# A change to a kernel

A Trainium2 kernel in raw Bass for eight cores. Each change is traced through the code before it is run; then its result is given, and at the end why.

## The inputs

From the reference program:

~~~python
D_MODEL = 1024
BATCH = 1
SEQ = 256
DEPTH = 2
CHUNK = 64
N_MIXERS = 2
EPS = 1e-6
NEG_INF = -1e30
SG_BLOCK = 128
SG_GROUPS = 8
SG_HALF = 3 * D_MODEL
SG_GROUP_DIM = SG_HALF // SG_GROUPS
ATT_HEADS = 16
ATT_KV_HEADS = 4
ATT_HEAD_DIM = 64
ATT_GROUP = ATT_HEADS // ATT_KV_HEADS
WINDOW = 128
W_CHUNKS = WINDOW // CHUNK
BAND = W_CHUNKS * CHUNK
REL_BUCKETS = 32
REL_MAX_DIST = 128
PEER_HEADS = 8
PEER_NKEYS = 128
PEER_EXPERTS = PEER_NKEYS * PEER_NKEYS
PEER_TOPK = 16
PEER_DK = 256
PEER_DK_HALF = PEER_DK // 2
PEER_TOKEN_BLOCK = 128
N_A_LAYERS = (DEPTH + 1) // 2
N_B_LAYERS = DEPTH // 2
kernel_name = "hybrid_gmlp_swa_sink_peer"
_drawn_inputs = setup_inputs
def setup_inputs(seed: int = 0) -> dict:
    key = jax.random.key(seed)
    ks = iter(jax.random.split(key, 32))
    def nrm(shape, scale):
        return jax.random.normal(next(ks), shape, jnp.float32) * scale
    D = D_MODEL
    qkv_w = (ATT_HEADS + 2 * ATT_KV_HEADS) * ATT_HEAD_DIM
    return {
        "x": nrm((BATCH, SEQ, D), 1.0),
        "rel_bias": nrm((REL_BUCKETS, ATT_HEADS), 0.5),
        "norm_mix_g": 1.0 + nrm((DEPTH, D), 0.02),
        "norm_ffn_g": 1.0 + nrm((DEPTH, D), 0.02),
        "norm_out_g": 1.0 + nrm((D,), 0.02),
        "sg_w_in": nrm((N_A_LAYERS, D, 2 * SG_HALF), D ** -0.5),
        "sg_b_in": nrm((N_A_LAYERS, 2 * SG_HALF), 0.02),
        "sg_ln_g": 1.0 + nrm((N_A_LAYERS, SG_HALF), 0.02),
        "sg_ln_b": nrm((N_A_LAYERS, SG_HALF), 0.02),
        "sg_w_s": nrm((N_A_LAYERS, SG_GROUPS, SG_BLOCK, SG_BLOCK), SG_BLOCK ** -0.5),
        "sg_b_s": 1.0 + nrm((N_A_LAYERS, SG_GROUPS, SG_BLOCK), 0.02),
        "sg_w_out": nrm((N_A_LAYERS, SG_HALF, D), SG_HALF ** -0.5),
        "sg_b_out": nrm((N_A_LAYERS, D), 0.02),
        "att_w_qkv": nrm((N_B_LAYERS, D, qkv_w), D ** -0.5),
        "att_b_qkv": nrm((N_B_LAYERS, qkv_w), 0.02),
        "att_sinks": nrm((N_B_LAYERS, ATT_HEADS), 0.5),
        "att_w_o": nrm((N_B_LAYERS, ATT_HEADS * ATT_HEAD_DIM, D), (ATT_HEADS * ATT_HEAD_DIM) ** -0.5),
        "att_b_o": nrm((N_B_LAYERS, D), 0.02),
        "peer_w_query": nrm((DEPTH, D, PEER_HEADS * PEER_DK), D ** -0.5),
        "peer_b_query": nrm((DEPTH, PEER_HEADS * PEER_DK), 0.02),
        "peer_sub_keys": nrm((DEPTH, PEER_HEADS, 2, PEER_NKEYS, PEER_DK_HALF), PEER_DK_HALF ** -0.5),
        "peer_u": nrm((DEPTH, PEER_EXPERTS, D), D ** -0.5),
        "peer_v": nrm((DEPTH, PEER_EXPERTS, D), PEER_TOPK ** -0.5),
    }
def setup_inputs(seed=0):
    import zlib
    import numpy as np
    out = dict(_drawn_inputs(seed))
    spreads = {}
    factors = {'norm_ffn_g': 7.975,
     'norm_out_g': 23.535,
     'sg_ln_g': 9.944,
     'sg_ln_b': 10.501,
     'sg_b_s': 8.764,
     'att_b_qkv': 17.845,
     'att_sinks': 23.055,
     'att_b_o': 15.491,
     'peer_b_query': 8.075,
     'sg_b_out': 4.469,
     'rel_bias': 4.946}
    for name, (base, spread) in spreads.items():
        noise = np.random.default_rng([zlib.crc32(name.encode()), seed]).standard_normal(out[name].shape)
        drawn = base * np.exp(spread * noise) if base else spread * noise
        out[name] = __import__('jax').numpy.asarray(drawn.astype(out[name].dtype))
    for name, factor in factors.items():
        out[name] = (out[name] * factor).astype(out[name].dtype)
    return out
~~~

## The kernel

This version passes the check below. Parts that the changes do not touch are left out, as marked.

~~~python
from contextlib import ExitStack
import concourse.bass as bass
from concourse import mybir
F32 = mybir.dt.float32
F32R = mybir.dt.float32r
U32 = mybir.dt.uint32
ACT = mybir.ActivationFunctionType
ALU = mybir.AluOpType
AX = mybir.AxisListType
CORES = 8
P = 128
D = 1024
T = 256
CHUNK = 64
OWN = CHUNK
COPIES = P // OWN
DC = D // P
HALF = 512
HALVES = D // HALF
HALF_BLOCKS = HALF // P
SG = 3072
# ... lines 22 to 31 left out
HEAD_DIM = 64
KV_HEADS = 4
BUCKETS = 32
PEER_HEADS = 8
KEYS = 128
EXPERTS = KEYS * KEYS
TOPK = 16
# ... lines 39 to 41 left out
DONE = 16
PER_GROUP = 4
AT_V = 0
AT_U = AT_V + PER_GROUP * V_GROUPS
AT_OUT = AT_U + PER_GROUP * V_GROUPS
AT_Q = [AT_OUT + SG // P, 0]
PER_HEAD = 2
HEAD_COLS = 2 * P
AT_AQ = AT_Q[0] + PER_HEAD * PEER_HEADS
AT_KV = AT_AQ + DC
AT_WO = AT_KV + PER_GROUP
# ... lines 53 to 59 stand in the diff
EXT_AFTER = 3
# ... lines 61 to 63 left out
DIAGS = 4
GB = 3
SCORED = 4
# ... lines 67 to 69 left out
QUARTER = D // COPIES
SLOTS = [PEER_HEADS * TOPK, PEER_HEADS * TOPK // COPIES]
# ... lines 72 to 74 left out
AQ_COLS = D // COPIES
PAIRS = AQ_COLS // P
LOGITS = COPIES * PAIRS
OWN_CHUNKS = DC // 2
# ... lines 79 to 83 left out
QUERY_AT = {2: 1, 3: 6, 4: 11, 5: 16, 6: 21, 7: 33}
# ... lines 85 to 93 stand in the diff
    def __init__(self, eng, sem):
        self.eng, self.sem, self.n = eng, sem, 0
    def add(self, ins):
        ins.then_inc(self.sem, 1)
        self.n += 1
    def wait(self, but=0):
        self.eng.wait_ge(self.sem, self.n - but)
    def link(self, ins):
        self.add(ins)
        self.wait()
def build(nc, a, out):
    with ExitStack() as ctx:
        def sem(name):
            return ctx.enter_context(nc.semaphore(name))
# ... lines 108 to 115 left out
        def take(name, shape, dtype=F32):
            t = at(name, shape, dtype, cursor[0])
            cursor[0] += size(shape)
            return t
# ... lines 120 to 130 left out
        KB = 1024
        raw = take("raw", [P, RAW, D])
        x = take("x_sb", [P, D])
        h = take("h_sb", [P, D])
        gain = take("gain", [P, D])
        ident = take("ident", [P, P])
        token_sum = take("token_sum", [P, P])
# ... lines 138 to 140 left out
        q_bias = take("q_bias", [P, 2, 2 * PEER_HEADS])
        iota = take("iota", [P, TOPK])
        ones = take("ones", [P, 1])
        eps = take("eps", [P, 1])
        diag = take("diag", [P, DIAGS, P])
        bias_hl = take("bias_hl", [2 * BIAS_ROWS, HALF], F32R)
        expert = take("expert", [P, PEER_HEADS * TOPK], U32)
        expert_uv = take("expert_uv", [P, SPLIT, 2], U32)
        gate = take("gate", [P, PEER_HEADS * TOPK])
        gate_sum = take("gate_sum", [P, PEER_HEADS])
        dot = take("dot", [P, SLOTS[0]])
        act_v = take("act_v", [P, SLOTS[0]])
        ssq = take("ssq", [P, 6, HALVES])
        ssum = take("ssum", [P, 6])
        std = take("std", [P, 6])
        rstd = take("rstd", [P, 6])
        rstd_own = take("rstd_own", [P, 1])
# ... lines 158 to 166 left out
        bs = take("bs", [P, SG_GROUPS])
# ... lines 168 to 174 stand in the diff
        hT, kv_bias, out_bias_q, gain_q = within(
            h0, h0 + 11 * KB, ("hT", [P, DC, P], F32), ("kv_bias", [P, HALF], F32), ("out_bias_q", [P, QUARTER], F32),
# ... lines 177 to 179 left out
        keys, = within(w0, w0 + 8 * KB, ("keys", [P, 2 * PEER_HEADS, KEYS], F32))
# ... lines 181 to 185 left out
        work, cand, rest, spare, top_v, top_i, cand_v, cand_i, cand_ij, idx_ab, copies, aq_bias = within(
# ... lines 187 to 193 left out
        scores, q_sb, qT, mask = within(g0, g0 + 9 * KB, ("scores", [P, SCORED, 2, KEYS], F32), ("q_sb", [P, 2, HEAD_COLS], F32),
# ... lines 195 to 206 left out
        kv_sb, kT, aq_sb, aqT, probs, probsT = within(
            e0, e0 + 16 * KB, ("kv_sb", [P, HALF], F32), ("kT", [P, 2, P], F32), ("aq_sb", [P, AQ_COLS], F32),
            ("aqT", [P, PAIRS, P], F32), ("probs", [P, LOGITS, P], F32), ("probsT", [P, LOGITS, P], F32))
        attT, xq, xg = within(e1 - 8 * KB, e1, ("attT", [P, DC, OWN], F32), ("xq", [P, QUARTER], F32),
                              ("xg", [P, QUARTER], F32))
        top, neg_top, total, sink_e = (take(n, [P, LOGITS]) for n in ("top", "neg_top", "total", "sink_e"))
# ... lines 213 to 229 stand in the diff
        (ident_in, token_sum_in, gain_in, bias_rows_in, const_in, ws_rows_in, ws_in, keys_in,
         att_bias_in, att_rows_in, y_out) = (
            sem(n) for n in (
# ... lines 233 to 267 left out
        def _(sp):
            sp.dma_start(x[:], a["x_win"]).then_inc(x_in[0], DONE)
# ... lines 270 to 276 stand in the diff
                            bias_rows_in, DONE)
                    sp.dma_start(token_sum[:], a["token_sum"]).then_inc(token_sum_in, DONE)
                held = n - RAW
                if AT_U <= held < SPLITS:
# ... lines 281 to 292 stand in the diff
        @block.gpsimd
        def _(pool):
# ... lines 295 to 306 left out
            def gather(layer, s):
# ... lines 308 to 314 left out
                if s >= UV:
                    pool.wait_ge(slot_done, n - UV + 1)
                elif layer == 1 and n % UV == UV - 1:
                    pool.wait_ge(own_mm, HALVES)
                pool.indirect_dma_start(uv[:, n % UV, :], None, a[f"experts{layer}"], bass.IndirectOffsetOnAxis(
                    expert[:, s:s + 1], 0), bounds_check=EXPERTS - 1, oob_is_err=False).then_inc(uv_in[n % UV], DONE)
            pool.memset(ones[:], 1.0).then_inc(consts_set, 1)
            pool.memset(eps[:], EPS).then_inc(consts_set, 1)
# ... lines 323 to 329 stand in the diff
            pool.dma_start(ws_rows[:], a["ws_rows"]).then_inc(ws_rows_in, DONE)
            pool.dma_start(gain[:], a["ffn0"].partition_broadcast(P)).then_inc(gain_in, DONE)
# ... lines 332 to 337 left out
            pool.dma_start(keys[:], a["keys"][0]).then_inc(keys_in, DONE)
            pool.wait_ge(x_added, HALVES)
            for to, name in ((copies, "copies"), (aq_bias, "aq_bias"), (out_bias_q, "out_bias_q"), (kv_bias, "kv_bias"),
                             (gain_q, "gain_q")):
                pool.dma_start(to[:], a[name]).then_inc(att_rows_in, DONE)
            for to, name in ((att_bias, "rel_bias"), (mask, "mask")):
                pool.dma_start(to[:], a[name]).then_inc(att_bias_in, DONE)
# ... lines 345 to 352 stand in the diff
        @block.scalar
        def _(act):
            def split_hi(n):
                if n >= SPLITS:
                    return
                act.wait_ge(raw_in[n % RAW], DONE * (n // RAW + 1))
# ... lines 359 to 361 left out
            def norm_stats(k, n_added):
                for half in range(HALVES):
                    act.wait_ge(x_added, n_added + half + 1)
                    nc.scalar.activation(h[:, half_cut(half)], x[:, half_cut(half)], ACT.Square,
                                         accum_out=ssq[:, k, half:half + 1]).then_inc(ssq_done, 1)
            def norm_root(k, n_sum):
                act.wait_ge(ssum_done, n_sum)
                nc.scalar.activation(std[:, k:k + 1], ssum[:, k:k + 1], ACT.Sqrt, scale=1.0 / D,
                                     bias=eps[:]).then_inc(std_done, 1)
# ... lines 371 to 387 left out
            def query_scored(u):
                act.wait_ge(score_mm, u + 1)
                if u >= SCORED:
                    act.wait_ge(unit_done, u - SCORED + 1)
                nc.scalar.activation(scores[:, u % SCORED, :, :].rearrange("p m n -> p (m n)"),
                                     ps[:, u % 2, 0:2 * KEYS], ACT.Copy).then_inc(score_done, 1)
# ... lines 394 to 457 left out
            for i in range(PER_GROUP * V_GROUPS):
# ... lines 459 to 470 left out
                if i == 11:
                    act.wait_ge(v_rstd_done, 1)
                    nc.scalar.activation(v_ext[:], v_ext[:], ACT.Identity, scale=v_rstd[:, 1:2],
                                         bias=ext_shift[:]).then_inc(v_hat_done, 1)
# ... lines 475 to 483 left out
            norm_root(N_FFN0, 2)
            nc.scalar.preload_act_table(ACT.Exp)
            query_out(0)
            query_turned(0)
            query_scored(0)
            query_out(1)
            query_turned(1)
            query_scored(1)
            gate_exp(0, 0)
# ... lines 493 to 498 left out
            nc.scalar.activation(aqT[:].rearrange("p i t -> p (i t)"), ps[:, 7, 0:AQ_COLS], ACT.Copy).then_inc(
# ... lines 500 to 511 stand in the diff
                nc.scalar.activation(probsT[:, e * PAIRS:(e + 1) * PAIRS, :].rearrange("p j t -> p (j t)"),
                                     ps[:, (4, 6)[e], :], ACT.Copy).then_inc(probsT_done, 1)
            act.wait_ge(pv_mm, 1)
            nc.scalar.activation(attT[:, 0:4, :].rearrange("p m t -> p (m t)"), ps[:, 5, 0:4 * OWN],
                                 ACT.Copy).then_inc(attT_done, 1)
# ... lines 517 to 523 stand in the diff
                act.wait_ge(pe_done, AT_Q[1] + OWN_CHUNKS * (u + 1))
                if u >= 2:
                    act.wait_ge(qT_mm, PEER_HEADS + u - 1)
                nc.scalar.activation(q_sb[:, u % 2, :], ps[:, (5, 0)[u % 2], 0:HEAD_COLS], ACT.Copy).then_inc(q_done, 1)
            def own_query_scored(u):
                act.wait_ge(score_mm, PEER_HEADS + u + 1)
                nc.scalar.activation(scores[:, u, :, :].rearrange("p m n -> p (m n)"), ps[:, 2, u % 2 * 2 * KEYS:(u % 2 + 1) * 2 * KEYS],
                                     ACT.Copy).then_inc(score_done, 1)
            def own_h(half):
                act.wait_ge(own_mm, half + 1)
                nc.scalar.activation(h[:, half_cut(half)], ps[:, ACC + half, :], ACT.Copy,
                                     scale=rstd[:, N_FFN1:N_FFN1 + 1]).then_inc(h_done, 1)
            own_query_out(0)
            own_query_scored(0)
            act.wait_ge(rstd_done, N_FFN1 + 1)
            for half in range(HALVES):
                own_h(half)
            own_query_out(1)
            own_query_scored(1)
            gate_exp(1, 0)
            experts(1)
            nc.scalar.preload_act_table(ACT.Sqrt)
            act.wait_ge(slot_done, sum(SLOTS))
# ... lines 547 to 553 stand in the diff
            seq = Count(dve, dve_seq)
            def split_lo(n):
# ... lines 556 to 558 left out
                nc.vector.tensor_tensor(w_lo[:, n % RING, :], raw[:, n % RAW, :], w_hi[:, n % RING, :].bitcast(F32),
                                        ALU.subtract).then_inc(lo_done, 1)
# ... lines 561 to 609 left out
            def find_indices(k0, k1, among=TOPK):
                seq.wait()
                shape = [P, 2, k1 - k0, among]
                to = work[:, :, k0:k1, 0:among]
                seq.link(nc.vector.tensor_tensor(
                    to, cand_ij[:, :, k0:k1].unsqueeze(3).broadcast_to(shape),
                    iota[:, 0:among].unsqueeze(1).unsqueeze(1).broadcast_to(shape), ALU.is_equal))
                seq.add(nc.vector.tensor_tensor(to, to, top_i[:, :, 0:among].unsqueeze(2).broadcast_to(shape), ALU.mult))
# ... lines 618 to 632 stand in the diff
                        seq.wait(but=1)
                        seq.add(nc.vector.max_index(top_i[:, p, 0:8], top_v[:, p, 0:8], s_of[p]))
                    if known:
# ... lines 636 to 642 stand in the diff
                            grid.rearrange("p (i j) -> p i j", j=8), top_v[:, 0, 0:8].unsqueeze(2).broadcast_to([P, 8, 8]),
# ... lines 644 to 677 left out
                else:
                    seq.link(find_experts(u, 8 if known else 0, TOPK))
                    nc.vector.scalar_tensor_tensor(
                        expert_uv[:], expert[:, SLOTS[layer] - SPLIT:SLOTS[layer]].unsqueeze(2).broadcast_to([P, SPLIT, 2]),
                        2.0, iota[:, 0:2].unsqueeze(1).broadcast_to([P, SPLIT, 2]), ALU.mult, ALU.add).then_inc(unit_done, 1)
            def unit_gate(layer, u):
# ... lines 684 to 699 stand in the diff
                    if s >= SLOTS[layer] - SPLIT:
                        dve.wait_ge(last_u_in[s - SLOTS[layer] + SPLIT], DONE * (layer + 1))
                    else:
                        dve.wait_ge(uv_in[r], DONE * lap)
                    if s0 + s:
# ... lines 705 to 712 stand in the diff
                            if s == at_slot + OWN_TURNED:
# ... lines 714 to 719 left out
                    if layer == 0 and s == BIAS_MASK_AT:
# ... lines 721 to 727 stand in the diff
            dve.wait_ge(ssq_done, HALVES)
            nc.vector.tensor_tensor(ssum[:, N_WIN:N_WIN + 1], ssq[:, N_WIN, 0:1], ssq[:, N_WIN, 1:2],
# ... lines 730 to 753 left out
            for c in range(DC):
                at_col = c % HALF_BLOCKS * P + c // HALF_BLOCKS * EXT
                ins = nc.vector.scalar_tensor_tensor(hT_ext[:, c, :], ps[:, 2, at_col:at_col + EXT], gain_cols[:, 0, c:c + 1],
# ... lines 757 to 841 left out
            for half in range(HALVES):
                nc.vector.scalar_tensor_tensor(h[:, half_cut(half)], x[:, half_cut(half)], rstd[:, N_FFN0:N_FFN0 + 1],
                                               gain[:, half_cut(half)], ALU.mult, ALU.mult).then_inc(h_done, 1)
# ... lines 845 to 848 left out
            evict_hT(N_MIX1, 6)
            norm_rstd(N_MIX1, 3)
# ... lines 851 to 883 stand in the diff
                gain_cols[:, N_FFN1 - N_FFN0 + 1, :].rearrange("p (j c) -> p c j", c=PAIRS).unsqueeze(3).broadcast_to(
                    [P, PAIRS, COPIES, OWN]), ALU.mult).then_inc(hT_done, 1)
            dve.wait_ge(gain_in, 2 * DONE)
            nc.vector.tensor_tensor(xg[:], xq[:], gain[:, 0:QUARTER], ALU.mult).then_inc(xg_done, 1)
            norm_rstd(N_FFN1, 0)
            rstd_on_diagonal(N_FFN1)
            def own_query_turned(u):
                dve.wait_ge(qT_mm, PEER_HEADS + u + 1)
                if u >= 2:
# ... lines 893 to 899 stand in the diff
            for part in range(UNIT_PARTS):
                unit_part(1, 0, part)
# ... lines 902 to 908 left out
        def _(pe):
            def three(to, l_hi, l_lo, r_hi, r_lo, start, stop):
                nc.tensor.matmul(to, l_hi, r_hi, start=start, stop=False)
                nc.tensor.matmul(to, l_hi, r_lo, start=False, stop=False)
                return nc.tensor.matmul(to, l_lo, r_hi, start=False, stop=stop)
            def add_bias(to, row, start=False):
# ... lines 915 to 921 stand in the diff
                    c = 2 * q + i
# ... lines 923 to 948 left out
            def quarters(n, bank, l, start, stop):
                chunk_in(n)
                for j in range(COPIES):
                    mm = nc.tensor.matmul(ps[j * OWN:(j + 1) * OWN, bank, 0:QUARTER], l,
                                          raw[:, n % RAW, j * QUARTER:(j + 1) * QUARTER], start=start, stop=stop,
                                          skip_group_check=True)
                mm.then_inc(pe_done, 1)
# ... lines 956 to 965 left out
            def turn(bank, of):
                for m in range(of.shape[1] // P):
                    mm = nc.tensor.matmul(ps[:, bank, m * P:(m + 1) * P], of[:, m * P:(m + 1) * P], rstd_diag[:],
                                          start=True, stop=True, skip_group_check=True)
                mm.then_inc(qT_mm, 1)
            def query_turn(u):
# ... lines 972 to 976 left out
                turn(4 + u % 2, q_sb[:, u % 2, 0:HEAD_COLS])
            def query_score(u):
                pe.wait_ge(qT_done, 2 * (u + 1))
                if u == 0:
                    pe.wait_ge(keys_in, DONE)
                if u >= 2:
                    pe.wait_ge(score_done, u - 1)
                for m in range(2):
                    mm = nc.tensor.matmul(ps[:, u % 2, m * KEYS:(m + 1) * KEYS], qT[:, u % 2, m, :],
                                          keys[:, 2 * u + m, :], start=True, stop=True, skip_group_check=True)
                mm.then_inc(score_mm, 1)
            def query1():
                def products(u):
                    if u >= 2:
                        pe.wait_ge(q_done, PEER_HEADS + u - 1)
                    for c in range(DC):
# ... lines 993 to 995 left out
                        for j in range(COPIES):
                            at_col = c % 2 * HALF + j * HEAD_COLS
                            mm = nc.tensor.matmul(ps[j * OWN:(j + 1) * OWN, (5, 0)[u % 2], 0:HEAD_COLS],
                                                  own_hT[:, c % PAIRS, c // PAIRS, :],
                                                  raw[:, n % RAW, at_col:at_col + HEAD_COLS], start=c == 0, stop=c == DC - 1,
                                                  skip_group_check=True)
                        if c % 2:
                            mm.then_inc(pe_done, 1)
# ... lines 1004 to 1016 stand in the diff
                        pe.wait_ge(score_done, PEER_HEADS + u - 1)
                    for m in range(2):
                        for g in range(COPIES):
                            rows = slice(g * OWN, (g + 1) * OWN)
                            at_col = (u % 2 * 2 + m) * KEYS
                            mm = nc.tensor.matmul(ps[rows, 2, at_col:at_col + KEYS], qT[:, u % 2, m, rows],
                                                  keys[:, 2 * (UNITS[1] * g + u) + m, :], start=True, stop=True,
                                                  skip_group_check=True)
                    mm.then_inc(score_mm, 1)
                def whole(half):
                    pe.wait_ge(xg_done, 1)
# ... lines 1028 to 1038 stand in the diff
                turn_own(1)
                score_own(1)
                return products, turn_own, score_own
            def experts(layer):
                s0 = SLOT0[layer]
                for s in range(SLOTS[layer]):
# ... lines 1045 to 1055 left out
                    else:
                        for j in range(COPIES):
                            mm = nc.tensor.matmul(ps[j * OWN:(j + 1) * OWN, OWN_ACC, 0:QUARTER], diag[:, at_diag, 0:OWN],
# ... lines 1059 to 1064 stand in the diff
                            if 0 <= after < DC // A_SLOT:
                                for c in range(A_SLOT * after, A_SLOT * (after + 1)):
# ... lines 1067 to 1206 left out
            for c in range(4, DC):
                query_product(1, c)
# ... lines 1209 to 1225 stand in the diff
                at_col = c % 2 * HALF + piece * (HALF // 2)
                return nc.tensor.matmul(ps[:, bank, 0:HALF // 2], hT[:, c, :], raw[:, n % RAW, at_col:at_col + HALF // 2],
# ... lines 1228 to 1237 left out
            for c in range(DC):
# ... lines 1239 to 1246 left out
                if c == 3:
                    pe.wait_ge(aqT_done, 1)
                    pe.wait_ge(kT_done, 1)
                    for e in range(2):
                        half_rows = slice(HEAD_DIM * e, HEAD_DIM * (e + 1))
# ... lines 1252 to 1266 stand in the diff
                pe.wait_ge(probsT_done, e + 1)
                by_parity = probsT[:, e * PAIRS:(e + 1) * PAIRS, :].rearrange(
                    "p (g i) (b t) -> p b i g t", i=2, t=OWN)[:, :, i]
                for b in range(2):
                    mm = nc.tensor.matmul(
                        ps[HEAD_DIM * b:HEAD_DIM * (b + 1), (5, 7)[kv // 2], 2 * (kv % 2) * OWN:2 * (kv % 2 + 1) * OWN],
                        kv_sb[:, 2 * P + kv * HEAD_DIM:2 * P + (kv + 1) * HEAD_DIM], by_parity[:, b, :, :],
                        start=True, stop=True, skip_group_check=True)
# ... lines 1275 to 1281 stand in the diff
            mm.then_inc(tr_done, 1)
            pe.wait_ge(hT_done, HT_AFTER[N_FFN1])
# ... lines 1284 to 1290 stand in the diff
    import numpy as np
# ... lines 1292 to 1295 left out
def window(core):
    import numpy as np
    c, twin = divmod(core, 2)
# ... lines 1299 to 1304 left out
def kernel(**inputs):
# ... lines 1306 to 1319 left out
    stream = np.concatenate([
# ... lines 1321 to 1324 left out
        axis=0)
# ... lines 1326 to 1332 stand in the diff
        "gain_q": np.repeat(w["norm_out_g"].reshape(COPIES, QUARTER), OWN, axis=0),
# ... lines 1334 to 1342 left out
        "iota": np.tile(np.arange(TOPK, dtype=np.float32), (P, 1)),
# ... lines 1344 to 1356 left out
    for core in range(CORES):
        c, own, before, twin = window(core)
# ... lines 1359 to 1374 left out
        mine = {
# ... lines 1376 to 1379 left out
            "ws_rows": np.concatenate([ws, ws_ext.reshape(SG_GROUPS, EXT, P)], axis=1).transpose(2, 0, 1),
# ... lines 1381 to 1387 stand in the diff
    nc = bacc.Bacc("TRN2", target_bir_lowering=False, num_devices=1)
# ... lines 1389 to 1394 left out
~~~

## The check

Each version is built for the chip and then run in the instruction-level simulator with its race detector on. The run must end, and the outputs must be finite and agree with the reference within bounds. A version can fail by a data race, a semaphore race, a deadlock, NaN or inf, wrong values, a read of memory that it has not written, or a refusal by the build. The simulator fills memory that was never written with NaN and refuses most reads of bytes that still belong to an earlier tile.

## Change 1, to the kernel above

~~~diff
--- before.py
+++ after.py
@@ -53,7 +53,8 @@
 AT_Q[1] = AT_WO + DC
 CHUNKS = AT_Q[1] + PER_HEAD * PEER_HEADS
 SPLITS = AT_Q[0]
-HELD_BACK = AT_AQ + DC // 2
+HELD_BACK = AT_AQ
+HELD_PAIRS = (CHUNKS - HELD_BACK) // 2
 RAW = 18
 RING = 5
 AHEAD = 4
@@ -85,9 +86,10 @@
 A_SLOT = 2
 Q_OUT, Q_TURN, Q_TURNED, Q_SCORE, Q_SCORED = 4, 5, 6, 7, 8
 BIAS_MASK_AT = 8
+BIAS_MM_AT = 56
 OWN_QUERY_AT = {2: 1, 3: 7}
 OWN_OUT, OWN_TURN, OWN_TURNED, OWN_SCORE, OWN_SCORED = 1, 2, 3, 4, 5
-CONSTS = 4
+CONSTS = 5
 ATT_ROWS = 5
 N_WIN, N_EXT, N_FFN0, N_MIX1, N_FFN1, N_OUT = range(6)
 class Count:
@@ -168,7 +170,9 @@
         row_sum = take("row_sum", [P, SG_GROUPS])
         att_bias = take("att_bias", [P, LOGITS, P])
         sink = take("sink", [P, LOGITS])
-        idle = take("idle", [P, 1])
+        role = take("role", [P, 2])
+        held_at = take("held_at", [P, HELD_PAIRS])
+        held_row = take("held_row", [P, HELD_PAIRS], U32)
         h0 = region(11 * KB)
         hT_hi, hT_lo, hT_ext = within(h0, h0 + 11 * KB, ("hT_hi", [P, DC, P], F32R), ("hT_lo", [P, DC, P], F32R),
                                       ("hT_ext", [P, DC, EXT], F32))
@@ -213,17 +217,21 @@
         assert cursor[0] <= nc.sbuf_usable_end, (cursor[0], nc.sbuf_usable_end)
         ps = ctx.enter_context(nc.psum_tensor("ps", [P, 8, HALF], F32))
         ACC = 6
-        OWN_ACC = 3
+        OWN_ACC = 1
+        SUMS = 3
         def half_cut(half):
             return slice(half * HALF, (half + 1) * HALF)
         own_hT = hT[:, 0:PAIRS, :].rearrange("p c (j t) -> p c j t", t=OWN)
         yq = h[:, half_cut(1)]
+        idle, active = role[:, 0:1], role[:, 1:2]
         raw_in = [sem(f"raw_in{s}") for s in range(RAW)]
         uv_in = [sem(f"uv_in{s}") for s in range(UV)]
         gb_in = [sem(f"gb_in{s}") for s in range(GB)]
         last_u_in = [sem(f"last_u_in{s}") for s in range(SPLIT)]
         keys1_in = sem("keys1_in")
         tail_set = sem("tail_set")
+        held_row_done = sem("held_row_done")
+        held_in = [sem(f"held_in{s}") for s in range(RAW // 2)]
         x_in = [sem("x_in_win"), sem("x_in_ext")]
         gain_cols_in, xT_done, ext_ssq_done, ext_diag_done, ext_sum_mm, bcast_mm = (
             sem(n) for n in ("gain_cols_in", "xT_done", "ext_ssq_done", "ext_diag_done", "ext_sum_mm", "bcast_mm"))
@@ -270,7 +278,7 @@
             sp.dma_start(ident[:], a["ident"]).then_inc(ident_in, DONE)
             sp.dma_start(gain_cols[:], a["gain_cols"]).then_inc(gain_cols_in, DONE)
             sp.dma_start(x_ext[:], a["x_ext"]).then_inc(x_in[1], DONE)
-            for n in range(CHUNKS):
+            for n in range(HELD_BACK):
                 if n == AHEAD:
                     for copy in range(2):
                         sp.dma_start(bias_rows[copy * BIAS_ROWS:(copy + 1) * BIAS_ROWS, :], a["bias_rows"]).then_inc(
@@ -281,12 +289,10 @@
                     sp.wait_ge(lo_done, held + 1)
                 elif held >= 0:
                     sp.wait_ge(pe_done, held + 1)
-                if n == HELD_BACK:
-                    sp.wait_ge(slot_done, SLOTS[0] - 4)
-                if n == AT_Q[1] + OWN_CHUNKS:
-                    sp.wait_ge(score_mm, PEER_HEADS)
-                    sp.dma_start(keys[:], a["keys"][1]).then_inc(keys1_in, DONE)
                 sp.dma_start(raw[:, n % RAW, :], a["stream"][n]).then_inc(raw_in[n % RAW], DONE)
+            sp.wait_ge(score_mm, PEER_HEADS)
+            sp.wait_ge(pe_done, AT_WO)
+            sp.dma_start(keys[:], a["keys"][1]).then_inc(keys1_in, DONE)
             sp.wait_ge(y_done, 1)
             sp.dma_start(out, yq).then_inc(y_out, DONE)
             sp.wait_ge(y_out, DONE)
@@ -323,7 +329,7 @@
             pool.memset(tail[:], 0.0).then_inc(tail_set, 1)
             pool.wait_ge(tail_set, 1)
             pool.wait_ge(hi_done, LOADS_AFTER)
-            for to, name in ((iota, "iota"), (idle, "idle"), (sink, "sink"), (q_bias, "q_bias")):
+            for to, name in ((iota, "iota"), (role, "role"), (held_at, "held_at"), (sink, "sink"), (q_bias, "q_bias")):
                 pool.dma_start(to[:], a[name]).then_inc(const_in, DONE)
             for to, name in ((ws, "ws"), (ws_ext, "ws_ext"), (bs, "bs")):
                 pool.dma_start(to[:], a[name]).then_inc(ws_in, DONE)
@@ -345,8 +351,17 @@
             for s in range(SLOTS[0] - SPLIT):
                 gather(0, s)
             gather_halves(0)
-            pool.wait_ge(dot_done, SLOTS[0])
-            pool.dma_start(gain[:, 0:QUARTER], a["ffn1_q"]).then_inc(gain_in, DONE)
+            pool.wait_ge(held_row_done, 1)
+            for k in range(HELD_PAIRS):
+                n = HELD_BACK + 2 * k
+                pool.wait_ge(pe_done, n + 2 - RAW)
+                pool.indirect_dma_start(raw[:, n % RAW:n % RAW + 2, :].rearrange("p a d -> p (a d)"), None, a["held"],
+                                        bass.IndirectOffsetOnAxis(held_row[:, k:k + 1], 0),
+                                        bounds_check=HELD_PAIRS * P - 1, oob_is_err=False).then_inc(
+                    held_in[n % RAW // 2], DONE)
+                if k == RAW // 2 - 1:
+                    pool.wait_ge(dot_done, SLOTS[0])
+                    pool.dma_start(gain[:, 0:QUARTER], a["ffn1_q"]).then_inc(gain_in, DONE)
             for s in range(SLOTS[1] - SPLIT):
                 gather(1, s)
             gather_halves(1)
@@ -500,12 +515,15 @@
                 aqT_done, 1)
             act.wait_ge(kT_mm, 1)
             nc.scalar.activation(kT[:].rearrange("p i k -> p (i k)"), ps[:, 6, 0:2 * P], ACT.Copy).then_inc(kT_done, 1)
-            act.wait_ge(neg_top_done, 1)
-            for j in range(LOGITS):
-                nc.scalar.activation(probs[:, j, :], ps[:, 2 + j // PAIRS, j % PAIRS * P:(j % PAIRS + 1) * P], ACT.Exp,
-                                     bias=neg_top[:, j:j + 1], accum_out=total[:, j:j + 1]).then_inc(prob_exp, 1)
-            act.wait_ge(sink_sum, 1)
-            nc.scalar.activation(sink_e[:], sink_e[:], ACT.Exp).then_inc(prob_exp, 1)
+            for e in range(2):
+                act.wait_ge(neg_top_done, e + 1)
+                for i in range(PAIRS):
+                    j = e * PAIRS + i
+                    nc.scalar.activation(probs[:, j, :], ps[:, 2 + e, i * P:(i + 1) * P], ACT.Exp,
+                                         bias=neg_top[:, j:j + 1], accum_out=total[:, j:j + 1]).then_inc(prob_exp, 1)
+                act.wait_ge(sink_sum, e + 1)
+                some = slice(e * PAIRS, (e + 1) * PAIRS)
+                nc.scalar.activation(sink_e[:, some], sink_e[:, some], ACT.Exp).then_inc(prob_exp, 1)
             nc.scalar.preload_act_table(ACT.Sqrt)
             for e in range(2):
                 act.wait_ge(probsT_mm, e + 1)
@@ -517,7 +535,7 @@
             act.wait_ge(xq_done, 1)
             nc.scalar.activation(aq_sb[:], xq[:], ACT.Square, accum_out=ssq[:, N_FFN1, 0:1]).then_inc(xq_ssq_done, 1)
             act.wait_ge(ssq_mm, 1)
-            nc.scalar.activation(std[:, N_FFN1:N_FFN1 + 1], ps[:, 1, 0:1], ACT.Sqrt, scale=1.0 / D,
+            nc.scalar.activation(std[:, N_FFN1:N_FFN1 + 1], ps[:, SUMS, 0:1], ACT.Sqrt, scale=1.0 / D,
                                  bias=eps[:]).then_inc(std_done, 1)
             nc.scalar.preload_act_table(ACT.Exp)
             def own_query_out(u):
@@ -547,7 +565,7 @@
             nc.scalar.activation(h[:, half_cut(0)], ps[:, OWN_ACC, 0:QUARTER], ACT.Square,
                                  accum_out=ssq[:, N_OUT, 0:1]).then_inc(out_ssq_done, 1)
             act.wait_ge(ssq_mm, 2)
-            nc.scalar.activation(std[:, N_OUT:N_OUT + 1], ps[:, 1, 0:1], ACT.Sqrt, scale=1.0 / D,
+            nc.scalar.activation(std[:, N_OUT:N_OUT + 1], ps[:, SUMS, 0:1], ACT.Sqrt, scale=1.0 / D,
                                  bias=eps[:]).then_inc(std_done, 1)
         @block.vector
         def _(dve):
@@ -618,15 +636,20 @@
             def find_experts(u, k0, k1, among=TOPK):
                 seq.wait()
                 seq.link(nc.vector.tensor_reduce(idx_ab[:, :, k0:k1], work[:, :, k0:k1, 0:among], AX.X, ALU.add))
-                seq.link(nc.vector.tensor_scalar(idx_ab[:, 1, k0:k1], idx_ab[:, 1, k0:k1], idle[:], None, ALU.add))
+                seq.link(nc.vector.tensor_scalar(idx_ab[:, 1, k0:k1], idx_ab[:, 1, k0:k1], idle, None, ALU.add))
                 return nc.vector.scalar_tensor_tensor(expert[:, u * TOPK + k0:u * TOPK + k1], idx_ab[:, 0, k0:k1],
                                                       float(KEYS), idx_ab[:, 1, k0:k1], ALU.mult, ALU.add)
             def unit_part(layer, u, part):
                 s_of = [scores[:, u % SCORED, p, :] for p in range(2)]
+                if u == 0 and part == 0:
+                    s_of = [ps[:, (0, 2)[layer], p * KEYS:(p + 1) * KEYS] for p in range(2)]
                 known = 1 if u == 0 else 0
                 seq.wait()
                 if part == 0:
-                    dve.wait_ge(score_done, layer * PEER_HEADS + u + 1)
+                    if u == 0:
+                        dve.wait_ge(score_mm, layer * PEER_HEADS + 1)
+                    else:
+                        dve.wait_ge(score_done, layer * PEER_HEADS + u + 1)
                     for p in range(2):
                         seq.add(nc.vector.max(top_v[:, p, 0:8], s_of[p]))
                     for p in range(2):
@@ -636,7 +659,7 @@
                         seq.wait()
                         seq.link(nc.vector.scalar_tensor_tensor(idx_ab[:, 0, 0:1], top_i[:, 0, 0:1], float(KEYS),
                                                                 top_i[:, 1, 0:1], ALU.mult, ALU.add))
-                        nc.vector.tensor_scalar(expert[:, 0:1], idx_ab[:, 0, 0:1], idle[:], None,
+                        nc.vector.tensor_scalar(expert[:, 0:1], idx_ab[:, 0, 0:1], idle, None,
                                                 ALU.add).then_inc(first_done, 1)
                         grid = rest[:, 0:64]
                         seq.link(nc.vector.tensor_tensor(
@@ -684,16 +707,10 @@
                 dve.wait_ge(exp_done, UNIT0[layer] + u + 1)
                 seq.link(nc.vector.reciprocal(gate_sum[:, u:u + 1], gate_sum[:, u:u + 1]))
                 part = gate[:, u * TOPK:(u + 1) * TOPK]
-                seq.link(nc.vector.tensor_scalar(part, part, gate_sum[:, u:u + 1], None, ALU.mult))
+                seq.link(nc.vector.tensor_scalar(part, part, gate_sum[:, u:u + 1], active, ALU.mult, ALU.mult))
             def experts(layer):
                 s0 = SLOT0[layer]
                 cols, spread = ((P, ident[:]), (OWN, token_sum[:, 0:OWN]))[layer]
-                def place(s):
-                    dve.wait_ge(gelu_done, s0 + s + 1)
-                    if s0 + s >= DIAGS:
-                        dve.wait_ge(slot_done, s0 + s - DIAGS + 1)
-                    nc.vector.tensor_scalar(diag[:, (s0 + s) % DIAGS, 0:cols], spread, act_v[:, s:s + 1],
-                                            gate[:, s:s + 1], ALU.mult, ALU.mult).then_inc(diag_done, 1)
                 unit_gate(layer, 0)
                 for s in range(SLOTS[layer]):
                     r, lap = slot_place(layer, s)
@@ -705,8 +722,6 @@
                         dve.wait_ge(dot_done, s0 + s)
                     nc.vector.tensor_tensor_reduce(gain[:], uv[:, r, 0:D], h[:], 1.0, 0.0, ALU.mult, ALU.add,
                                                    dot[:, s:s + 1]).then_inc(dot_done, 1)
-                    if s:
-                        place(s - 1)
                     u, i = divmod(s, TOPK)
                     if layer == 1:
                         for v, at_slot in OWN_QUERY_AT.items():
@@ -721,7 +736,12 @@
                         dve.wait_ge(att_bias_in, 2 * DONE)
                         nc.vector.tensor_tensor(att_bias[:], att_bias[:], mask[:].unsqueeze(1).broadcast_to(
                             [P, LOGITS, P]), ALU.add).then_inc(mask_added, 1)
-                place(SLOTS[layer] - 1)
+                        nc.vector.tensor_copy(held_row[:], held_at[:]).then_inc(held_row_done, 1)
+                    dve.wait_ge(gelu_done, s0 + s + 1)
+                    if s0 + s >= DIAGS:
+                        dve.wait_ge(slot_done, s0 + s - DIAGS + 1)
+                    nc.vector.tensor_scalar(diag[:, (s0 + s) % DIAGS, 0:cols], spread, act_v[:, s:s + 1],
+                                            gate[:, s:s + 1], ALU.mult, ALU.mult).then_inc(diag_done, 1)
             dve.wait_ge(x_in[0], DONE)
             nc.vector.tensor_tensor_reduce(h[:, half_cut(1)], x[:, half_cut(1)], x[:, half_cut(1)], 1.0, 0.0, ALU.mult,
                                            ALU.add, ssq[:, N_WIN, 1:2]).then_inc(ssq_done, 1)
@@ -851,33 +871,36 @@
             dve.wait_ge(att_rows_in, ATT_ROWS * DONE)
             seq.add(nc.vector.tensor_scalar(aq_bias[:], aq_bias[:], HEAD_DIM ** -0.5, None, ALU.mult))
             dve.wait_ge(rstd_mm, 1)
-            seq.link(nc.vector.tensor_scalar(rstd_own[:], ps[:, 1, 0:1], HEAD_DIM ** -0.5, None, ALU.mult))
+            seq.link(nc.vector.tensor_scalar(rstd_own[:], ps[:, 6, 2 * P:2 * P + 1], HEAD_DIM ** -0.5, None, ALU.mult))
             nc.vector.scalar_tensor_tensor(aq_sb[:], ps[:, 5, 0:QUARTER], rstd_own[:], aq_bias[:], ALU.mult,
                                            ALU.add).then_inc(aq_done, 1)
             k_cut, v_cut = slice(0, HALF // 2), slice(HALF // 2, HALF)
             dve.wait_ge(k_mm, 1)
             nc.vector.scalar_tensor_tensor(kv_sb[:, k_cut], ps[:, 4, 0:HALF // 2], rstd[:, N_MIX1:N_MIX1 + 1],
                                            kv_bias[:, k_cut], ALU.mult, ALU.add).then_inc(k_done, 1)
-            dve.wait_ge(logit_mm, 1)
-            seq.link(nc.vector.tensor_reduce(top[:].rearrange("p (e i) -> p e i", e=2),
-                                             ps[:, 2:4, :].rearrange("p e (i k) -> p e i k", k=P), AX.X, ALU.max))
-            seq.link(nc.vector.tensor_tensor(top[:], top[:], sink[:], ALU.max))
-            nc.vector.tensor_scalar(neg_top[:], top[:], -1.0, None, ALU.mult).then_inc(neg_top_done, 1)
-            nc.vector.tensor_tensor(sink_e[:], sink[:], top[:], ALU.subtract).then_inc(sink_sum, 1)
+            halves_of = [slice(e * PAIRS, (e + 1) * PAIRS) for e in range(2)]
+            for e, some in enumerate(halves_of):
+                dve.wait_ge(logit_mm, e + 1)
+                seq.link(nc.vector.tensor_reduce(top[:, some], ps[:, 2 + e, :].rearrange("p (i k) -> p i k", k=P), AX.X,
+                                                 ALU.max))
+                seq.link(nc.vector.tensor_tensor(top[:, some], top[:, some], sink[:, some], ALU.max))
+                nc.vector.tensor_scalar(neg_top[:, some], top[:, some], -1.0, None, ALU.mult).then_inc(neg_top_done, 1)
+                nc.vector.tensor_tensor(sink_e[:, some], sink[:, some], top[:, some], ALU.subtract).then_inc(sink_sum, 1)
             dve.wait_ge(pe_done, AT_WO)
             nc.vector.scalar_tensor_tensor(kv_sb[:, v_cut], ps[:, 0, 0:HALF // 2], rstd[:, N_MIX1:N_MIX1 + 1],
                                            kv_bias[:, v_cut], ALU.mult, ALU.add).then_inc(v_done, 1)
-            dve.wait_ge(prob_exp, LOGITS + 1)
-            seq.link(nc.vector.tensor_tensor(total[:], total[:], sink_e[:], ALU.add))
-            seq.link(nc.vector.reciprocal(total[:], total[:]))
-            for j in range(LOGITS):
-                nc.vector.tensor_scalar(probs[:, j, :], probs[:, j, :], total[:, j:j + 1], None, ALU.mult).then_inc(
-                    probs_done, 1)
+            for e, some in enumerate(halves_of):
+                dve.wait_ge(prob_exp, (PAIRS + 1) * (e + 1))
+                seq.link(nc.vector.tensor_tensor(total[:, some], total[:, some], sink_e[:, some], ALU.add))
+                seq.link(nc.vector.reciprocal(total[:, some], total[:, some]))
+                for j in range(e * PAIRS, (e + 1) * PAIRS):
+                    nc.vector.tensor_scalar(probs[:, j, :], probs[:, j, :], total[:, j:j + 1], None, ALU.mult).then_inc(
+                        probs_done, 1)
             dve.wait_ge(pv_mm, 1)
             nc.vector.tensor_copy(attT[:, 4:8, :].rearrange("p m t -> p (m t)"), ps[:, 7, 0:4 * OWN]).then_inc(
                 attT_done, 1)
             dve.wait_ge(pe_done, AT_Q[1])
-            nc.vector.tensor_tensor(xq[:], ps[:, 3, 0:QUARTER], out_bias_q[:], ALU.add).then_inc(xq_done, 1)
+            nc.vector.tensor_tensor(xq[:], ps[:, OWN_ACC, 0:QUARTER], out_bias_q[:], ALU.add).then_inc(xq_done, 1)
             dve.wait_ge(tr_done, 8)
             nc.vector.tensor_tensor(
                 own_hT, ps[:, 0, 0:PAIRS * P].rearrange("p (c j t) -> p c j t", c=PAIRS, t=OWN),
@@ -893,7 +916,7 @@
                     dve.wait_ge(score_mm, PEER_HEADS + u - 1)
                 nc.vector.tensor_tensor(
                     qT[:, u % 2, :, :].rearrange("p m (g t) -> p m g t", t=OWN),
-                    ps[:, (4, 1)[u % 2], 0:2 * P].rearrange("p (m g t) -> p m g t", m=2, t=OWN),
+                    ps[:, (4, 3)[u % 2], 0:2 * P].rearrange("p (m g t) -> p m g t", m=2, t=OWN),
                     q_bias[:, 1, :].rearrange("p (g u m) -> p u m g", u=UNITS[1], m=2)[:, u].unsqueeze(3).broadcast_to(
                         [P, 2, COPIES, OWN]), ALU.add).then_inc(qT_done, 1)
             own_query_turned(0)
@@ -915,7 +938,10 @@
                 select = own_sum_r[0:2 * BIAS_ROWS, row:row + 1].broadcast_to([2 * BIAS_ROWS, P])
                 return nc.tensor.matmul(to, select, bias_hl[:], start=start, stop=not start)
             def chunk_in(n):
-                pe.wait_ge(raw_in[n % RAW], DONE * (n // RAW + 1))
+                if n >= HELD_BACK:
+                    pe.wait_ge(held_in[n % RAW // 2], DONE * ((n - HELD_BACK) // RAW + 1))
+                else:
+                    pe.wait_ge(raw_in[n % RAW], DONE * (n // RAW + 1))
             def win_products(n, q, bank):
                 pe.wait_ge(lo_done, n + 1)
                 for i in range(2):
@@ -1004,13 +1030,13 @@
                         if u == 0 and c == 1:
                             pe.wait_ge(token_sum_in, DONE)
                             pe.wait_ge(xq_ssq_done, 1)
-                            nc.tensor.matmul(ps[:, 1, 0:1], token_sum[:], ssq[:, N_FFN1, 0:1], start=True, stop=True,
+                            nc.tensor.matmul(ps[:, SUMS, 0:1], token_sum[:], ssq[:, N_FFN1, 0:1], start=True, stop=True,
                                              skip_group_check=True).then_inc(ssq_mm, 1)
                 def turn_own(u):
                     pe.wait_ge(q_done, PEER_HEADS + u + 1)
                     if u >= 2:
                         pe.wait_ge(qT_done, 2 * PEER_HEADS + u - 1)
-                    turn((4, 1)[u % 2], q_sb[:, u % 2, :])
+                    turn((4, 3)[u % 2], q_sb[:, u % 2, :])
                 def score_own(u):
                     pe.wait_ge(qT_done, 2 * PEER_HEADS + u + 1)
                     if u >= 2:
@@ -1028,11 +1054,11 @@
                     nc.tensor.matmul(ps[:, ACC + half, :], copies[:, half, :], xg[:], start=True,
                                      stop=True).then_inc(own_mm, 1)
                 products(0)
-                nc.tensor.matmul(ps[:, OWN_ACC, 0:QUARTER], ident[:], xq[:], start=True, stop=False, skip_group_check=True)
                 pe.wait_ge(diag_rstd_done, 3)
                 turn_own(0)
                 pe.wait_ge(keys1_in, DONE)
                 score_own(0)
+                nc.tensor.matmul(ps[:, OWN_ACC, 0:QUARTER], ident[:], xq[:], start=True, stop=False, skip_group_check=True)
                 whole(0)
                 whole(1)
                 products(1)
@@ -1059,6 +1085,11 @@
                                                   uv[:, r, D + j * QUARTER:D + (j + 1) * QUARTER], start=False, stop=last,
                                                   skip_group_check=True)
                     mm.then_inc(slot_done, 1)
+                    if layer == 0 and s == BIAS_MM_AT:
+                        pe.wait_ge(mask_added, 1)
+                        for e in range(2):
+                            nc.tensor.matmul(ps[:, 2 + e, :], ident[:], att_bias[:, e * PAIRS:(e + 1) * PAIRS, :], start=True,
+                                             stop=False, skip_group_check=True)
                     if layer == 0:
                         for u, at_slot in QUERY_AT.items():
                             after = s - at_slot
@@ -1209,17 +1240,13 @@
             query_turn(1)
             query_score(1)
             experts(0)
-            pe.wait_ge(mask_added, 1)
-            for e in range(2):
-                nc.tensor.matmul(ps[:, 2 + e, :], ident[:], att_bias[:, e * PAIRS:(e + 1) * PAIRS, :], start=True, stop=False,
-                                 skip_group_check=True)
             transposes(x, x_added, HALVES)
             pe.wait_ge(hT_done, HT_AFTER[N_MIX1])
             for c in range(DC):
                 quarters(AT_AQ + c, 5, hT[:, c, 0:OWN], c == 0, c == DC - 1)
             pe.wait_ge(rstd_done, N_MIX1 + 1)
             pe.wait_ge(att_rows_in, ATT_ROWS * DONE)
-            nc.tensor.matmul(ps[:, 1, 0:1], copies[:, 0, :], rstd[:, N_MIX1:N_MIX1 + 1], start=True,
+            nc.tensor.matmul(ps[:, 6, 2 * P:2 * P + 1], copies[:, 0, :], rstd[:, N_MIX1:N_MIX1 + 1], start=True,
                              stop=True).then_inc(rstd_mm, 1)
             def key_value(c, piece, bank):
                 n = AT_KV + c // 2
@@ -1252,15 +1279,15 @@
                         for i in range(PAIRS):
                             mm = nc.tensor.matmul(ps[:, 2 + e, i * P:(i + 1) * P], aqT[half_rows, i, :],
                                                   kT[half_rows, i % 2, :], start=False, stop=True, skip_group_check=True)
-                    mm.then_inc(logit_mm, 1)
+                        mm.then_inc(logit_mm, 1)
+            for j in range(COPIES):
+                nc.tensor.matmul(ps[j * OWN:(j + 1) * OWN, OWN_ACC, 0:QUARTER], ident[:, 0:OWN],
+                                 x[:, j * QUARTER:(j + 1) * QUARTER], start=True, stop=False, skip_group_check=True)
             for j in range(LOGITS):
                 pe.wait_ge(probs_done, j + 1)
                 mm = nc.tensor.transpose(ps[:, (4, 6)[j // PAIRS], j % PAIRS * P:(j % PAIRS + 1) * P], probs[:, j, :], ident[:])
                 if j % PAIRS == PAIRS - 1:
                     mm.then_inc(probsT_mm, 1)
-            for j in range(COPIES):
-                nc.tensor.matmul(ps[j * OWN:(j + 1) * OWN, 3, 0:QUARTER], ident[:, 0:OWN],
-                                 x[:, j * QUARTER:(j + 1) * QUARTER], start=True, stop=False, skip_group_check=True)
             pe.wait_ge(v_done, 1)
             for kv in (0, 2, 1, 3):
                 e, i = kv % 2, kv // 2
@@ -1275,7 +1302,7 @@
             mm.then_inc(pv_mm, 1)
             pe.wait_ge(attT_done, 2)
             for m in range(DC):
-                quarters(AT_WO + m, 3, attT[:, m, :], False, m == DC - 1)
+                quarters(AT_WO + m, OWN_ACC, attT[:, m, :], False, m == DC - 1)
             pe.wait_ge(xq_done, 1)
             for i in range(PAIRS):
                 mm = nc.tensor.transpose(ps[:, 0, i * P:(i + 1) * P], xq[:, i * P:(i + 1) * P], ident[:])
@@ -1284,7 +1311,7 @@
             own_products, own_turn, own_score = query1()
             experts(1)
             pe.wait_ge(out_ssq_done, 1)
-            nc.tensor.matmul(ps[:, 1, 0:1], token_sum[:], ssq[:, N_OUT, 0:1], start=True, stop=True,
+            nc.tensor.matmul(ps[:, SUMS, 0:1], token_sum[:], ssq[:, N_OUT, 0:1], start=True, stop=True,
                              skip_group_check=True).then_inc(ssq_mm, 1)
 def buckets(rel):
     import math
@@ -1326,7 +1353,8 @@
     bias_rows = np.concatenate([b_in[v_order], b_in[:SG], w["sg_b_out"][0]]).reshape(-1, HALF)
     bias_rows = np.concatenate([bias_rows, np.zeros((BIAS_ROWS - len(bias_rows), HALF), np.float32)])
     everyone = {
-        "stream": stream,
+        "stream": stream[:HELD_BACK],
+        "held": stream[HELD_BACK:].reshape(HELD_PAIRS, 2, P, D).transpose(0, 2, 1, 3).reshape(HELD_PAIRS * P, 2 * D),
         "bias_rows": bias_rows,
         "kv_bias": np.tile(b_qkv[None, D:], (P, 1)),
         "aq_bias": np.repeat(b_qkv[:D][q_order].reshape(COPIES, QUARTER), OWN, axis=0),
@@ -1381,7 +1409,9 @@
             "bs": np.concatenate([b_s[:, own_at, :][:, own], b_s[:, before_at, :]], axis=1).T,
             "rel_bias": w["rel_bias"][rel_buckets(core)].reshape(OWN, P, 2, 2, 2, 2).transpose(5, 0, 3, 4, 2, 1).reshape(
                 P, LOGITS, P),
-            "idle": np.full((P, 1), twin * EXPERTS, np.float32),
+            "role": np.tile(np.array([[twin * EXPERTS, 1 - twin]], np.float32), (P, 1)),
+            "held_at": (np.arange(HELD_PAIRS)[None, :] * P + np.arange(P)[:, None]
+                        + twin * HELD_PAIRS * P).astype(np.float32),
             "mask": mask,
         }
         maps.append(everyone | {k: np.ascontiguousarray(v) for k, v in mine.items()})
~~~

### Trace

1. Hunks in order.
- Constants: HELD_BACK becomes 88 (AT_AQ) and HELD_PAIRS is 18. BIAS_MM_AT is 56 and CONSTS is 5.
- SBUF: `idle` is replaced by `role` [P,2]; `held_at` and `held_row` are new.
- PSUM: OWN_ACC moves from bank 3 to 1, and SUMS is bank 3.
- Semaphores: `held_row_done` and nine `held_in`.
- SP streams only 88 chunks, then loads layer-1 keys.
- Pool loads five constants, then 18 indirect pair loads into `raw`, with the `gain` load after the ninth.
- ACT and DVE: the softmax is split by e.
- `unit_part`: unit 0, part 0 reads scores from PSUM bank 0 or 2 and waits on `score_mm`.
- `unit_gate` multiplies by `active`; `place` moves into its own slot.
- PE: the bias matmuls move to slot 56, the `rstd` sum goes to bank 6 column 256, and the residual matmul moves earlier.
- Host: `held`, `role`, `held_at`.

2. Chunk numbers. With V_GROUPS = 6 (SG/HALF; its line is left out), AT_OUT is 48, AT_Q[0] 72, AT_AQ 88, AT_KV 96, AT_WO 100, AT_Q[1] 108 and CHUNKS 124. 36 chunks make 18 pairs. Pair 0 has n = 88, slots 16 and 17, `held_in[8]`. Pair 1 has n = 90, slots 0 and 1, `held_in[0]`. Pair 9 has n = 106, again `held_in[8]`, target 32 by `(n - HELD_BACK) // RAW + 1` = 2. Pair 17 has n = 122, slots 14 and 15. No pair wraps.

3. Can a pair overwrite unread raw? `pool.wait_ge(pe_done, n + 2 - RAW)` gives 72 for n = 88, so chunks 70 and 71 are finished. Those are split chunks, read from raw by ACT and DVE. `pe.wait_ge(lo_done, n + 1)`, printed in `win_products` and likely repeated for this range, puts their `w_lo` subtraction before the PE; the product code for this range is left out. For n = 106 the wait is 90, so 88 and 89 are consumed, and the first load of `held_in[8]` was already waited for. Two loads never share a semaphore in flight. The slots and semaphores close.

4. Deadlock through the Pool queue? Pairs 0 to 8 need `pe_done` up to 88, reached inside `experts(0)`. `dot_done` 128 needs only layer-0 gathers, issued earlier. Pair 9 needs 90, given by the AQ products on chunks already loaded. Pair 17 needs 106, before the last two WO chunks; the WO chunks up to that count, 100 to 105, came with pairs 6 to 8. `keys1_in` needs `pe_done` 100. No cycle.

5. Index data. Host row k*128+p holds both chunks of partition p after `transpose(0, 2, 1, 3)`. The indices are whole floats copied to U32. `held_row_done` is raised at slot 8 and awaited by Pool. The five loads match CONSTS; the const wait itself is left out. Twins get indices of 2304 and up, beyond the bound, so raw keeps finite earlier chunks; `active` is then 0 for them. Growth is 192 bytes a partition.

6. PSUM banks 2 and 3. The bias matmuls at slot 56 start both banks. The last layer-0 query begins at slot 33 and is scored by slot 41, and its turn waits for ACT's query copy. Logits follow with `start=False`. The old code kept the bias there across `transposes(x)` and the AQ products, so neither clears those banks. This closes.

7. Bank 1 as OWN_ACC. The residual is started after `hT_done`, and WO accumulates into it. `xq` is read before `pe.wait_ge(xq_done, 1)`, then `ident @ xq` restarts it. In layer 1 the other writers are banks 5 and 0 (products), 4 and 3 (turns), 2 (scores), 6 and 7, and 3 (SUMS). Nothing clears bank 1. The bank-6 column is read by DVE before `k_done`, ahead of the kT use. This closes.

8. Softmax split. Each e gives 4 + 1 `prob_exp` increments, and DVE waits for 5, then 10. `neg_top_done` and `sink_sum` reach 1, then 2. Column slices are disjoint. This closes.

9. `place(s)` at the end of iteration s. It needs `gelu_done` s+1, which follows dot s. Gate work of iteration s still precedes it. PE steps at slot s-1 need diag s-1, placed one iteration earlier. No new cycle.

10. `unit_part`, unit 0. Part 0 now has `s_of = [ps[:, (0, 2)[layer], ...]]` and `dve.wait_ge(score_mm, layer * PEER_HEADS + 1)`. The old wait, `score_done`, also ordered DVE after ACT's write of `scores[:, 0]`. The replacement is limited to `part == 0`; in every later part of unit 0, `s_of` is again `scores[:, 0, p, :]`. Does a later part read it? The printed lines of part 0 take only the best 8 of each half and a grid of 8 by 8, while TOPK is 16, so the remaining values may come from the full scores in a later part. The part selector would be pointless if no later part used `s_of`. Any consuming lines are left out.

11. Would such a later read be ordered by anything else? ACT's copy ends with `.then_inc(score_done, 1)`. DVE's `score_done` wait stands under `if part == 0`, in the branch for u other than 0. Parts of unit 0 in layer 1 follow one another in `for part in range(UNIT_PARTS)`, and the printed lines between them wait only on `seq`, DVE's own count. `score_mm` is raised by PE before ACT copies. So ACT's write and a later DVE read of `scores[:, 0]` in unit 0, if there is one, would have no edge, in both layers.

12. A second hazard in the same place. ACT's `query_scored(0)` reads bank 0 after `score_mm` 1, and DVE's max reads bank 0 after the same value. In layer 1 the pair meets in bank 2 at value 9. The Trainium skill's PSUM page counts a ScalarE read against a VectorE read of one bank and quadrant as a collision. Whether the simulator reports read against read is open.

13. PE overwriting the scores under DVE? `query_score(2)` comes in `experts(0)`, behind `diag_done` from DVE. `score_own(1)` uses columns 256 to 511 and waits for `qT_done` 18, a DVE increment whose place in DVE order is left out. No printed fault here.

14. Weighing. The held loads, the bank swap and the softmax split hold. The lost `score_done` wait is met first, at unit 0 of layer 0, with the same-bank reads beside it. Both would be unordered accesses, the first only if a later part reads `scores[:, 0]`. The values would probably be right by timing, so the forecast is a data race on `scores`, tempered by the left-out later parts.

Verdict before the run: it fails with a data race (chance of passing: 36 in 100).

### Result

The version failed with a data race.

~~~text
PsumBankConflict: PSUM bank conflict (core 0): Activation READ(ps) and the earlier DVE READ(ps) both use PSUM bank 0, partitions 0-31, and nothing orders them: the earlier instruction is DVE instruction #168 and engine Activation is only synchronized with DVE instructions through #164.
Prior Instruction I-2417 : DVE Max out=[dt.float32@top_v_109_set+16:[[32, 128], [1, 8]]] in=[dt.float32@ps_set+128:[[4096, 128], [1, 128]]]  update:S[dve_seq]++1
Current Instruction I-1518 : ACT Activation wait:S[score_mm]>=1 out=[dt.float32@scores_118_set:[[1024, 128], [1, 256]]] in=[dt.float32@ps_set:[[4096, 128], [1, 256]], 0, 1, 0] func=ActivationFunctionType.Copy  update:S[score_done]++1
~~~

## Trying a fix

Step 12 found it: at `score_mm` 1 ACT's copy and DVE's `Max` both read bank 0, and the same pair meets in bank 2 at value 9. Step 10's missing `score_done` wait is mended too, in case a left-out later part reads `scores`. `first_done` can release ACT after DVE's indexing.

~~~diff
--- before.py
+++ after.py
@@ -403,4 +403,6 @@
             def query_scored(u):
                 act.wait_ge(score_mm, u + 1)
+                if u == 0:
+                    act.wait_ge(first_done, 1)
                 if u >= SCORED:
                     act.wait_ge(unit_done, u - SCORED + 1)
@@ -546,4 +548,6 @@
             def own_query_scored(u):
                 act.wait_ge(score_mm, PEER_HEADS + u + 1)
+                if u == 0:
+                    act.wait_ge(first_done, 2)
                 nc.scalar.activation(scores[:, u, :, :].rearrange("p m n -> p (m n)"), ps[:, 2, u % 2 * 2 * KEYS:(u % 2 + 1) * 2 * KEYS],
                                      ACT.Copy).then_inc(score_done, 1)
@@ -662,4 +666,6 @@
                         nc.vector.tensor_scalar(expert[:, 0:1], idx_ab[:, 0, 0:1], idle, None,
                                                 ALU.add).then_inc(first_done, 1)
+                        dve.wait_ge(score_done, layer * PEER_HEADS + 1)
+                        s_of = [scores[:, u % SCORED, p, :] for p in range(2)]
                         grid = rest[:, 0:64]
                         seq.link(nc.vector.tensor_tensor(
~~~

DVE still takes the first index straight from PSUM. Its `seq.wait()` precedes `first_done`, so ACT's copy follows both reads, and `score_done` orders all later score reads, in either layer. The risks are a cycle, if left-out DVE lines before unit 0 need ACT's second query, a `first_done` count other than one per layer, and a second fault hidden in the held loads or bank moves. Passing is more likely than not. Chance of passing: 71 in 100.

The patched version failed with a data race.

~~~text
PsumBankConflict: PSUM bank conflict (core 0): Activation READ(ps) and the earlier DVE READ(ps) both use PSUM bank 2, partitions 0-31, and nothing orders them: the earlier instruction is DVE instruction #812 and engine Activation is only synchronized with DVE instructions through #810. Two engines may not access one 2048-byte PSUM bank within the same 32-partition quadrant at the same time, reads included and whether or not their bytes overlap (here partitions 0-127 on DVE and 0-127 on Activation): the bank is one single-ported RAM per partition and the hardware does not arbitrate. On trn2 the NEFF runs to completion and NRT reports TRAINIUM_NC_ERROR_TYPE_PSUM_COLLISION (NRT_EXEC_COMPLETED_WITH_ERR, code 1004), a colliding read can return corrupted data and a colliding Activation or DVE write is mostly dropped; measured for every pairing of a PE write, an Activation read or write and a DVE read or write in one block, clean across quadrants and across banks. Order the two with a semaphore wait, or put them on different banks. (neuron-cc's scheduler fences such pairs, in a pass concour
~~~

### A second try, on top of the first

The run shows that the bank 0 fault is gone and the first patch fell short in layer 1. The message puts DVE's bank 2 read at #812 and ACT's knowledge at #810; its instruction lines are cut. ACT's read there is most likely `own_query_scored(0)`, and #812 likely one of unit 0's `max` or `max_index` reads. The wait for `first_done` 2 cannot have supplied the order, so that count was likely reached in layer 0 already, by an increment on a left-out line; the first patch assumed one per layer. A repair can supply a count that rises exactly once a layer, after the four PSUM reads. The `idx_ab` instruction behind `seq.wait()` is such a place: a semaphore of its own can take the place of its `seq.link`, with DVE waiting for it as well.

~~~diff
--- before.py
+++ after.py
@@ -232,4 +232,5 @@
         tail_set = sem("tail_set")
         held_row_done = sem("held_row_done")
+        first_read = sem("first_read")
         held_in = [sem(f"held_in{s}") for s in range(RAW // 2)]
         x_in = [sem("x_in_win"), sem("x_in_ext")]
@@ -404,5 +405,5 @@
                 act.wait_ge(score_mm, u + 1)
                 if u == 0:
-                    act.wait_ge(first_done, 1)
+                    act.wait_ge(first_read, 1)
                 if u >= SCORED:
                     act.wait_ge(unit_done, u - SCORED + 1)
@@ -549,5 +550,5 @@
                 act.wait_ge(score_mm, PEER_HEADS + u + 1)
                 if u == 0:
-                    act.wait_ge(first_done, 2)
+                    act.wait_ge(first_read, 2)
                 nc.scalar.activation(scores[:, u, :, :].rearrange("p m n -> p (m n)"), ps[:, 2, u % 2 * 2 * KEYS:(u % 2 + 1) * 2 * KEYS],
                                      ACT.Copy).then_inc(score_done, 1)
@@ -662,6 +663,7 @@
                     if known:
                         seq.wait()
-                        seq.link(nc.vector.scalar_tensor_tensor(idx_ab[:, 0, 0:1], top_i[:, 0, 0:1], float(KEYS),
-                                                                top_i[:, 1, 0:1], ALU.mult, ALU.add))
+                        nc.vector.scalar_tensor_tensor(idx_ab[:, 0, 0:1], top_i[:, 0, 0:1], float(KEYS),
+                                                       top_i[:, 1, 0:1], ALU.mult, ALU.add).then_inc(first_read, 1)
+                        dve.wait_ge(first_read, layer + 1)
                         nc.vector.tensor_scalar(expert[:, 0:1], idx_ab[:, 0, 0:1], idle, None,
                                                 ALU.add).then_inc(first_done, 1)
~~~

`first_read` rises to 1 in layer 0 and 2 in layer 1, each time after `seq.wait()` has covered both `max` and both `max_index` reads, so ACT's copies follow them in banks 0 and 2. DVE's own wait replaces the removed link and orders the second increment after the first. One more semaphore is used. The remaining risks are a misread of the cut message and a later fault in layer 1. Passing is likely. Chance of passing: 80 in 100.

The patched version passed the check.

The last run confirms that a count rising once a layer orders both pairs of reads. That `first_done` had reached 2 before layer 1's reads is inferred: the lines that would show it are left out. The patched version was not run on a chip. The patch cures the fault and keeps unit 0's first read in PSUM, but gives up the overlap of those reads with ACT's copies. DVE's `score_done` wait, hoisted before `grid`, guesses at left-out later reads of `scores`. No run tested it alone, and it may be order that nothing needs.

## Why change 1 failed

The rule is on the Trainium skill's PSUM page: two engines in one bank and quadrant collide, reads against reads included. Before the change the `score_done` wait put DVE after ACT's copy, with its reads in SBUF. A wait for at least a count gives no order after a later increment once earlier increments have met it. A chip would be harmed if the reads overlap: the page measured the error and wrong data.

The trace in hindsight. Step 12 found the reported pair but left it open whether the simulator reports read against read; the first result settles that it does. Steps 10, 11 and 14 ranked a different race first, on `scores[:, 0]`, resting on left-out later parts. No run settles that race: the first reported the bank conflict, and both patches put DVE's later reads after `score_done`. Step 10's inference that a later part reads unit 0's copy may hold, but it rests on left-out lines. Step 14's claim that this race is met first is false. Step 14 kept the same-bank reads as a second fault beside it, so the right outcome came with the wrong race in front. Step 13's point about columns 256 to 511 protects nothing, because a PE write collides with a DVE read anywhere in the same bank and quadrant; only an ordering can. In the patched version one is printed: `turn_own(1)` waits for `q_done`, which ACT raises for unit 1 after its copy of unit 0, and that copy waits for `first_read`.

To carry over. When a consumer is moved from an SBUF copy to the PSUM source, check whether the copying engine still reads that bank after the same semaphore value; two reads by different engines in one quadrant already conflict when nothing orders them. Order them with a count whose every increment is known.
